# A change to a kernel

A Trainium2 kernel in raw Bass. Each change is traced through the code before it is run; then its result is given, and at the end why.

## The inputs

From the reference program:

~~~python
D_MODEL = 2048
BATCH = 1
SEQ = 256
DEPTH = 1
DEC_BATCH = 8
DEC_SEQ = 4
PAST_LEN = 256
PAGE_SIZE = 128
N_HEADS = 16
HEAD_DIM = 64
D_ATTN = N_HEADS * HEAD_DIM
D_CONV = 1024
CONV_W = 3
D_FF = ((8 * D_MODEL // 3 + 255) // 256) * 256
Q_BLOCK = 128
RMS_EPS = 1e-6
ATTN_SCALE = HEAD_DIM ** -0.5
FORGET_BIAS_INIT = 4.0
IN_SIZES = (D_ATTN, D_ATTN, D_ATTN, N_HEADS, D_CONV, D_CONV, D_CONV, D_MODEL, D_MODEL)
N_IN = sum(IN_SIZES)
kernel_name = "fox_shortconv_gated_hybrid_step"
_drawn_inputs = setup_inputs
def setup_inputs(seed: int = 0) -> dict:
    key = jax.random.key(seed)
    ks = jax.random.split(key, 24)
    n_pages = PAST_LEN // PAGE_SIZE
    n_pool = (DEC_BATCH * n_pages * 5) // 4
    nrm = lambda k, shape, s=1.0: jax.random.normal(k, shape, jnp.float32) * s
    page_table = jax.random.permutation(ks[0], n_pool)[:DEC_BATCH * n_pages]
    page_table = page_table.reshape(DEC_BATCH, n_pages).astype(jnp.int32)
    return {
        "x_prompt": nrm(ks[1], (BATCH, SEQ, D_MODEL)),
        "x_sample": nrm(ks[2], (DEC_BATCH, DEC_SEQ, D_MODEL)),
        "cache_k": nrm(ks[3], (DEPTH, n_pool, PAGE_SIZE, N_HEADS, HEAD_DIM)),
        "cache_v": nrm(ks[4], (DEPTH, n_pool, PAGE_SIZE, N_HEADS, HEAD_DIM)),
        "cache_logf": jax.nn.log_sigmoid(FORGET_BIAS_INIT + nrm(ks[5], (DEPTH, n_pool, PAGE_SIZE, N_HEADS), 0.5)),
        "state_conv": nrm(ks[6], (DEPTH, DEC_BATCH, CONV_W - 1, D_CONV)),
        "page_table": page_table,
        "c_prompt": nrm(ks[7], (BATCH, D_MODEL)),
        "c_sample": nrm(ks[8], (DEC_BATCH, D_MODEL)),
        "w_ada": nrm(ks[9], (DEPTH, D_MODEL, 6 * D_MODEL), 0.5 * D_MODEL ** -0.5),
        "b_ada": nrm(ks[10], (DEPTH, 6 * D_MODEL), 0.02),
        "g_pre1": 1.0 + nrm(ks[11], (DEPTH, D_MODEL), 0.02),
        "w_in": nrm(ks[12], (DEPTH, D_MODEL, N_IN), D_MODEL ** -0.5),
        "b_f": FORGET_BIAS_INIT + nrm(ks[13], (DEPTH, N_HEADS), 0.5),
        "w_conv": nrm(ks[14], (DEPTH, CONV_W, D_CONV), CONV_W ** -0.5),
        "w_oa": nrm(ks[15], (DEPTH, D_ATTN, D_MODEL), D_ATTN ** -0.5),
        "w_ob": nrm(ks[16], (DEPTH, D_CONV, D_MODEL), D_CONV ** -0.5),
        "w_o": nrm(ks[17], (DEPTH, D_MODEL, D_MODEL), D_MODEL ** -0.5),
        "g_post1": 1.0 + nrm(ks[18], (DEPTH, D_MODEL), 0.02),
        "g_pre2": 1.0 + nrm(ks[19], (DEPTH, D_MODEL), 0.02),
        "w_ffn_in": nrm(ks[20], (DEPTH, D_MODEL, 2 * D_FF), D_MODEL ** -0.5),
        "w_ffn_out": nrm(ks[21], (DEPTH, D_FF, D_MODEL), D_FF ** -0.5),
        "g_post2": 1.0 + nrm(ks[22], (DEPTH, D_MODEL), 0.02),
    }
def setup_inputs(seed=0):
    import zlib
    import numpy as np
    out = dict(_drawn_inputs(seed))
    spreads = {}
    factors = {'cache_logf': 8.0, 'g_post1': 8.0, 'g_pre2': 23.221, 'g_post2': 33.091}
    for name, (base, spread) in spreads.items():
        noise = np.random.default_rng([zlib.crc32(name.encode()), seed]).standard_normal(out[name].shape)
        drawn = base * np.exp(spread * noise) if base else spread * noise
        out[name] = __import__('jax').numpy.asarray(drawn.astype(out[name].dtype))
    for name, factor in factors.items():
        out[name] = (out[name] * factor).astype(out[name].dtype)
    return out
~~~

## The kernel

This version passes the check below. Parts that the changes do not touch are left out, as marked.

~~~python
from contextlib import ExitStack, contextmanager
import numpy as np
import concourse.bass as bass
import concourse.mybir as mybir
from concourse.alu_op_type import AluOpType as ALU
F32 = mybir.dt.float32
F32R = mybir.dt.float32r
I32 = mybir.dt.int32
ACT = mybir.ActivationFunctionType
AX = mybir.AxisListType
P = 128
EPS = 1e-6
MASKED = -1e30
RAW = 4
SPLIT = 2
SK = 4
SN = 512
MT = SN // P
class Own:
    def __init__(self, eng, sem):
        self.eng, self.sem, self.n, self.turn = eng, sem, 0, 0
    def mark(self, ins):
        ins.then_inc(self.sem, 1)
        self.n += 1
# ... lines 25 to 27 left out
    def wait(self, n=None):
# ... lines 29 to 38 left out
def layer(nc, x_prompt, x_sample, cache_k, cache_v, cache_logf, state_conv, page_table, c_prompt,
# ... lines 40 to 42 left out
    _, TP, D = x_prompt.shape
    SB, ST, _ = x_sample.shape
    TS = SB * ST
    NT = TP + TS
    _, POOL, PAGE, H, DH = cache_k.shape
# ... lines 48 to 51 left out
    DFF = w_ffn_out.shape[1]
    KT = D // P
# ... lines 54 to 56 left out
    NC = 1 + SB
    NMOD = 6
    SCALE = DH ** -0.5
    PAST = NPG * PAGE
    assert PAGE == P and NPG == 2 and DH == 64 and TP == 2 * P and CW == 3 and KT == 16
    assert KA == 8 and KC == 8 and NT <= 512 and KF == 11 * SK and SB == 8 and ST == 4
    CQ, CK, CV = 0, DA, 2 * DA
    CF = 3 * DA
    CU = CF + H
    CB, CC = CU + DC, CU + 2 * DC
    CGA = CU + 3 * DC
# ... lines 68 to 75 stand in the diff
    N_O = N_MIX + MIXES * PER_MIX
    PER_O = KT // SK
    N_F1 = N_O + MIXES * PER_O
    F1S = DFF // SN
    PER_F1 = 2 * KT // SK
# ... lines 81 to 87 stand in the diff
    G_QKV = G_B1 + 1
    G_MIX = G_QKV + 3 * HALVES
    G_O = G_MIX + 4 * MIXES
# ... lines 91 to 93 left out
    BT = KT - MT
    R_PAGES = N_MIX // RAW
    PAGE_TURNS = SB // 2
    R_MIX = R_PAGES + NPG * PAGE_TURNS
# ... lines 98 to 105 stand in the diff
    A_QKV = A_B1 + 1
    ADA_MAIN = A_QKV + len(ADA_AT)
    O_ADA = 3
# ... lines 109 to 115 stand in the diff
    Q_X1 = Q_O + KT
    Q_F = Q_X1 + PIECES
    M_O = 0
# ... lines 119 to 124 left out
    ROW_BANK = (4, 5, 4, 5, 6, 7, 6, 7, 2, 3, 7, 2)
    KEYS = PAST + TS
    CT = KA // 2
    ctx = ExitStack()
    with ctx:
        def sem(name):
            return ctx.enter_context(nc.semaphore(name))
# ... lines 132 to 146 left out
        mods = place("mods", [P, NMOD * KT, NC])
        modA = place("modA", [P, KT, NC])
        modG = place("modG", [P, KT, NC])
        cT = place("cT", [P, KT, 32])
# ... lines 151 to 160 left out
        ada_sb = place("ada_sb", [P, SN])
        rstd = place("rstd", [P, NT])
        lfc = place("lfc", [P, SB, NPG, H], where=at[0] - -(-4 * NT // 32) * 32)
        raw = [place(f"raw{s}", [P, SK, SN]) for s in range(RAW)]
        off_split = at[0]
        w_hi, w_lo = zip(*[(place(f"w_hi{s}", [P, SK, SN], F32R), place(f"w_lo{s}", [P, SK, SN], F32R))
                           for s in range(SPLIT)])
        xT = place("xT", [P, KT, NT])
        off_act = at[0]
        a_hi = place("a_hi", [P, KT, NT], F32R)
        a_lo = place("a_lo", [P, KT, NT], F32R)
        R = at[0]
# ... lines 173 to 175 left out
        ada = [place(f"ada{s}", [P, SK, SN], where=R + s * SK * SN * 4) for s in range(RAW)]
# ... lines 177 to 192 left out
        xn = [place(f"xn{j}", [P, SK, NT], where=o_qkv + j * SK * NT * 4) for j in range(2)]
# ... lines 194 to 196 left out
        u_t = place("u_t", [P, MT, NT], where=o); o += MT * NT * 4
        conv = place("conv", [P, MT, NT], where=o); o += MT * NT * 4
        acc_C = place("acc_C", [P, MT, NT], where=o - MT * NT * 4)
        acc_B = place("acc_B", [P, MT, NT], where=tail)
        acc_u1 = place("acc_u1", [P, MT, NT], where=o_qkv + 3 * B_ACT8)
        acc_C1 = place("acc_C1", [P, MT, NT], where=o_qkv + 3 * B_ACT8 + MT * NT * 4)
        acc_half = (u_t, acc_C, acc_B, acc_u1, acc_C1)
# ... lines 204 to 218 left out
        after = place("after", [P, P], where=R + 3 * DA * 4 + TP * 4)
# ... lines 220 to 258 left out
        bank = [ctx.enter_context(nc.psum_tensor(f"bank{b}", [P, 512], F32)) for b in range(8)]
        s_c, s_rows, s_bf, s_x, s_wf, s_table, s_lfc = (sem(n) for n in (
            "c_in", "rows_in", "bf_in", "x_in", "wf_in", "table_in", "lfc_in"))
        raw_full = [sem(f"raw_full{s}") for s in range(RAW)]
        ada_full = [sem(f"ada_full{s}") for s in range(RAW)]
        ada_t_full = [sem(f"ada_t_full{s}") for s in range(RAW)]
        s_out, s_kout = sem("out_done"), sem("kout_done")
        raw_turn, mm_turn, ada_turn, bank_turn = (sem(n) for n in (
            "raw_turn", "mm_turn", "ada_turn", "bank_turn"))
        hi_done = sem("hi_done")
        act_hi, act_lo = sem("act_hi"), sem("act_lo")
        consts, c_sigm, c_silu, cT_ps, cT_ready = (sem(n) for n in (
            "consts", "c_sigm", "c_silu", "cT_ps", "cT_ready"))
        rows_ps, vec_ready, x_ps = sem("rows_ps"), sem("vec_ready"), sem("x_ps")
        ada_copied, ada_T, ada_mods = (sem(n) for n in ("ada_copied", "ada_T", "ada_mods"))
        sq_done, sqr_done, ms_ps, ms_done, root_done, x1_done, x1A_done, f_done = (sem(n) for n in (
# ... lines 275 to 281 stand in the diff
        wf_hi_done, wf_split = sem("wf_hi_done"), sem("wf_split")
        s_zout = sem("zout_done")
        fixed, cleared, pool_sel, sums_ready = (sem(n) for n in ("fixed", "cleared", "pool_sel", "sums_ready"))
        z_ready, z_ps, z_out = sem("z_ready"), sem("z_ps"), sem("z_out")
        z_made, y_made = sem("z_made"), sem("y_made")
        rowT_ps, rowT_a, rowT_d, suf_ps, suf_done, sufT_ps, sufT_done = (sem(n) for n in (
            "rowT_ps", "rowT_a", "rowT_d", "suf_ps", "suf_done", "sufT_ps", "sufT_done"))
        S_ps, S_max, S_exp, S_norm, PT_ps, PT_out, O_ps, O_hi, O_lo = (
            sem(n) for n in ("S_ps", "S_max", "S_exp", "S_norm", "PT_ps", "PT_out", "O_ps", "O_hi", "O_lo"))
        sK_ps, sK_a, sK_d, sK_new, sQ, sS_ps, sS_max, sS_exp, sS_norm, sP_ps, sP_out, sO_sb, sOT, sO_hi, sO_lo = (
            sem(n) for n in ("sK_ps", "sK_a", "sK_d", "sK_new", "sQ", "sS_ps", "sS_max", "sS_exp", "sS_norm",
                             "sP_ps", "sP_out", "sO_sb", "sOT", "sO_hi", "sO_lo"))
        page_used = sem("page_used")
        y_ps, y_out, y_out_d, s_yout = sem("y_ps"), sem("y_out"), sem("y_out_d"), sem("yout_done")
        own_act, own_dve, own_pool, own_sp = sem("own_act"), sem("own_dve"), sem("own_pool"), sem("own_sp")
        def slots(w):
# ... lines 298 to 305 stand in the diff
            if name == "k":
                return k_rows[0:min(P, NT - b * P), b, at_]
            return v_rows[half][:, b, :] if b < 2 else v_new[:, at_]
        def copy_row(eng, copy, n):
            dst = row_tile(n)
            eng.wait_ge(rowT_ps, n + 1)
            copy(dst, bank[ROW_BANK[n]][0:dst.shape[0], :]).then_inc((rowT_a, rowT_d)[n % 2], 1)
        def sample_out(e):
            rows = slice(DH * e, DH * e + DH)
            src = bank[6][rows, :].rearrange("p (r c x) -> p c r x", r=2, x=32)
# ... lines 316 to 320 left out
        def _(sp):
            def load_ada(m, s, src, ring=ada):
                sp.wait_ge(ada_turn, m + 1)
                sp.dma_start(ring[s][:, :, :], src).then_inc(ada_full[s], 16)
# ... lines 325 to 369 stand in the diff
                         for pg in range(NPG)]
                for kv, src in enumerate((cache_k, cache_v)):
                    slot = 2 * (s % 2) + kv
                    if s < 2:
                        sp.wait_ge(raw_turn, N_MIX + slot + 1)
                    elif kv == 0:
                        sp.wait_ge(sK_ps, 4 * (s - 1))
# ... lines 377 to 382 left out
            with sp.Fori(0, MIXES) as i:
                for t in range(PER_MIX):
# ... lines 385 to 388 left out
                    if t < 4:
                        src = wv_in[t, :, :, bass.ds(CGA + i * SN, SN)]
                    elif t < 6:
                        src = wv_oa[t - 4, :, :, bass.ds(i * SN, SN)]
                    elif t < 10:
                        src = wv_in[t - 6, :, :, bass.ds(CGB + i * SN, SN)]
                    else:
                        src = wv_ob[t - 10, :, :, bass.ds(i * SN, SN)]
                    if t in (4, 10):
                        sp.wait_ge(raw_turn, N_MIX + PER_MIX * i + t + 1)
                        sp.sem_inc(own_sp, 1)
                        sp.dma_start(raw[t % RAW][:, :, :], src).then_inc(raw_full[t % RAW], 16)
                    else:
                        load_w(N_MIX + PER_MIX * i + t, t % RAW, src)
            def load_o(i):
                for t in range(PER_O):
# ... lines 405 to 411 stand in the diff
                sp.wait_ge(m_done, MIXES + 1)
                load_group(ADA_MAIN + i, ada_o)
            load_o(O_ADA)
# ... lines 415 to 421 stand in the diff
                load_t(q)
            def load_f1(i, ga=None, first=False):
                for t in range(PER_F1):
                    col = (t // 4) * DFF + i * SN
                    load_w(N_F1 + PER_F1 * i + t, t % RAW, wv_f1[t % 4, :, :, bass.ds(col, SN)])
                    if first and t == 3:
                        for q in range(2, SK):
                            sp.wait_ge(ada_turn, SK * (ADA_T + 1) + q + 1)
# ... lines 430 to 441 left out
            for c in range(4):
                sp.wait_ge(y_out, 3 * c + 3 if c < 3 else 11)
                if c == 3:
                    sp.wait_ge(y_out_d, 1)
                cols = slice(SN * c, SN * c + SN)
                sp.dma_start(y_prompt[0].rearrange("(b p) n -> p b n", p=P)[:, :, cols], y_rows[:, 0:2, cols]).then_inc(s_yout, 16)
                sp.dma_start(y_sample.rearrange("s t n -> (s t) n")[:, cols], y_rows[0:TS, 2, cols]).then_inc(s_yout, 16)
# ... lines 449 to 455 stand in the diff
                        ada_transpose(between)
                    if inside is not None:
                        inside(mt)
# ... lines 459 to 481 stand in the diff
            pe.sem_inc(ada_turn, RAW)
            pe.sem_inc(ada_T, 1)
            def keep_warm(times, out=bank[6]):
                for _ in range(times):
                    pe.matmul(out[:, 0:TP], ones[:, 0:P], ones[:, 0:TP], start=True, stop=True)
# ... lines 487 to 489 left out
            for kt in range(KT):
                mm = pe.transpose(bank[6][:, NC * kt:NC * (kt + 1)], c_rows[:, kt * P:kt * P + P], ident[0:NC, 0:NC])
            mm.then_inc(cT_ps, 1)
            def turn_rows_in():
# ... lines 494 to 497 left out
                for kt in range(KC):
                    mm = pe.transpose(bank[5][:, 2 * P + 2 * SB * kt:2 * P + 2 * SB * (kt + 1)],
                                      st_rows[:, kt * P:kt * P + P], ident[0:2 * SB, 0:2 * SB])
                mm.then_inc(rows_ps, 1)
            def turn_x(kt):
                pe.wait_ge(s_x, 48)
                if kt >= 4:
                    pe.wait_ge(bank_turn, kt - 4 + 1)
                for b in range(3):
                    rows = min(P, NT - b * P)
                    mm = pe.transpose(bank[kt % 4][:, b * P:b * P + rows], x_rows[0:rows, b, kt * P:kt * P + P],
                                      ident[0:rows, 0:rows])
                mm.then_inc(x_ps, 1)
            def ada_group(g, ring=ada, late=0):
# ... lines 512 to 539 stand in the diff
                mm = pe.matmul(bank[7][:, b * P:b * P + rows], ones[0:rows, 0:P], diag[0:rows, b, 0:rows],
                               start=True, stop=True)
# ... lines 542 to 567 stand in the diff
                    ada_group(g, ring, late)
                if t == 3:
                    ada_transpose(g)
            for t in range(SK):
                product(N_B1 + t, t == 0, t == 3, G_B1, SK * t, a_hi, a_lo, t % SPLIT)
                ada_beside(A_B1, t, ada)
            pe.wait_ge(wf_split, 1)
            acc = bank[6][0:H, 0:NT]
            for kt in range(KT):
                pe.matmul(acc, wf_hi[:, kt, :], a_lo[:, kt, :], start=kt == 0, stop=False)
                pe.matmul(acc, wf_hi[:, kt, :], a_hi[:, kt, :], start=False, stop=False)
                mm = pe.matmul(acc, wf_lo[:, kt, :], a_hi[:, kt, :], start=False, stop=kt == KT - 1)
            mm.then_inc(f_ps, 1)
            def turn_z():
                pe.wait_ge(z_ready, 1)
                pe.wait_ge(f_z, 1)
                for kt in range(KC):
                    mm = pe.transpose(bank[6 + kt // 4][0:2 + 2 * SB, (kt % 4) * P:(kt % 4) * P + P],
                                      z_end[:, kt, :], ident[:, :])
                mm.then_inc(z_ps, 1)
            def turn_lf():
                pe.wait_ge(f_lf, 1)
                pe.wait_ge(z_out, 1)
                for b in range(3):
                    rows = min(P, NT - b * P)
                    mm = pe.transpose(bank[6][0:rows, H * b:H * b + H], lf[:, b * P:b * P + rows], ident[0:H, 0:H])
# ... lines 594 to 902 left out
        def _(act):
            own = Own(act, own_act)
            act.sem_inc(ada_copied, 1)
            def split_hi(n, s, use, buf):
                act.wait_ge(raw_full[s], 16 * use)
                act.wait_ge(mm_turn, MT * n + MT)
                nc.scalar.copy(w_hi[buf][:, :, :], raw[s][:, :, :]).then_inc(hi_done, 1)
# ... lines 910 to 921 left out
            nc.scalar.activation(c_sig[:, :, :], bank[6][:, 0:KT * NC].rearrange("p (k r) -> p k r", k=KT),
                                 ACT.Sigmoid).then_inc(c_sigm, 1)
# ... lines 924 to 939 stand in the diff
                    nc.scalar.copy(a_hi[:, k0 + a0:k0 + a0 + PIECE, TP:NT], xn[c % 2][:, a0:a0 + PIECE, TP:NT]
                                   ).then_inc(act_hi, 1)
# ... lines 942 to 953 left out
            def inverse_root(n, sums):
                act.wait_ge(ms_ps, sums)
                nc.scalar.activation(rstd[:, :], bank[7][:, 0:NT], ACT.Ln, scale=1.0 / D).then_inc(ms_done, 1)
# ... lines 957 to 999 stand in the diff
                if t == 2:
                    act.wait_ge(s_wf, 16)
                    nc.scalar.copy(wf_hi[:, :, :], wf[:, :, :]).then_inc(wf_hi_done, 1)
                if t == 3:
                    copy_ada(A_B1)
            split_round(ROUNDS + SK)
# ... lines 1006 to 1014 left out
            def evict(u, mt):
                n, t = N_QKV + u, u % PER_HALF
                dst = (qT, kT, vT)[t // 4][:, 4 * (u // PER_HALF) + mt, :]
# ... lines 1018 to 1282 left out
        def _(dve):
            own = Own(dve, own_dve)
            tt, ts, stt = nc.vector.tensor_tensor, nc.vector.tensor_scalar, nc.vector.scalar_tensor_tensor
            def split_lo(n, s, buf):
                dve.wait_ge(hi_done, n + 1)
                tt(w_lo[buf][:, :, :], raw[s][:, :, :], w_hi[buf][:, :, :].bitcast(F32),
                   ALU.subtract).then_inc(raw_turn, 1)
            def groups_done(n, mt):
                dve.wait_ge(mm_turn, MT * SPLIT + MT * n + mt + 1)
            def seqs(ap, kts):
                return ap.rearrange("p k (s t) -> p k s t", s=SB)
            def cond(tile, k0, kts):
                return tile[:, k0:k0 + kts, 1:NC].unsqueeze(3).broadcast_to([P, kts, SB, ST])
# ... lines 1296 to 1324 left out
            def first_root():
# ... lines 1326 to 1336 left out
                for b in range(3):
                    ins = ts(diag[:, b, :], ident[:, :], small[:, 6 + b:7 + b], None, ALU.mult)
                ins.then_inc(diag_done, 1)
            def first_rstd():
                dve.wait_ge(diag_ps, 1)
                nc.vector.tensor_copy(rstd[:, :], bank[7][:, 0:NT]).then_inc(rstd_ready, 1)
                dve.wait_ge(rstd_ready, 1)
            def inverse_root(n, sums):
                dve.wait_ge(ms_ps, sums)
                dve.wait_ge(ms_done, n)
                own.mark(ts(sq4[:, 1, :], bank[7][:, 0:NT], -0.5 / D, None, ALU.mult))
# ... lines 1348 to 1353 stand in the diff
                own.mark(tt(mods[:, lo_:hi_, :], mods[:, lo_:hi_, :],
                            bT[:, lo_:hi_].unsqueeze(2).broadcast_to([P, hi_ - lo_, NC]), ALU.add))
                own.wait()
            def scaled(dst, g0, part, plus, k0=0, k1=KT):
                own.mark(stt(dst[:, k0:k1, :], mods[:, part * KT + k0:part * KT + k1, :], plus,
                             vecT[:, g0 + k0:g0 + k1].unsqueeze(2).broadcast_to([P, k1 - k0, NC]), ALU.add, ALU.mult))
                own.wait()
            def split_act_lo(n, src, kt, hi, lo, kd):
# ... lines 1362 to 1406 stand in the diff
            for kt in range(KT):
# ... lines 1408 to 1448 stand in the diff
                                           st_T[:, :, :, :]))
            def make_z(half, u, C, n):
                dve.wait_ge(bank_turn, BT + MT * (G_UCB + n + 2))
                own.wait()
                for mt in range(MT):
                    kt = MT * half + mt
                    own.mark(tt(z_p[:, kt, CW - 1:CW - 1 + TP], C[:, mt, 0:TP], u[:, mt, 0:TP], ALU.mult))
                    own.mark(tt(z_s[:, kt, :, CW - 1:CW - 1 + ST], C[:, mt, TP:NT].rearrange("p (s t) -> p s t", s=SB),
                                u[:, mt, TP:NT].rearrange("p (s t) -> p s t", s=SB), ALU.mult))
                own.wait()
            def conv_taps(kt, mt, wc):
# ... lines 1460 to 1466 left out
                own.mark(ts(c_s, zs0, wc(0), None, ALU.mult))
                for tap in (1, 2):
                    zp, zs = z_at(tap)
                    own.wait()
                    own.mark(stt(c_p, zp, wc(tap), c_p, ALU.mult, ALU.add))
                    own.mark(stt(c_s, zs, wc(tap), c_s, ALU.mult, ALU.add))
# ... lines 1473 to 1503 stand in the diff
            add_ada(A_B1, A_B1)
            dve.wait_ge(s_bf, 16)
            dve.wait_ge(f_ps, 1)
            own.mark(ts(lfz[:, :], bank[6][0:H, 0:NT], bf[:, 0:1], None, ALU.add))
# ... lines 1508 to 1517 left out
            def copy_lf():
                dve.wait_ge(lfr_ps, 1)
                for b in range(3):
                    rows = min(P, NT - b * P)
                    ins = nc.vector.tensor_copy(lfr[0:rows, b, :], bank[6][0:rows, H * b:H * b + H])
# ... lines 1523 to 1918 left out
def kernel(**inputs):
# ... lines 1920 to 1927 left out
    B, T, D = arrays["in_x_prompt"].shape
    SB, ST, _ = arrays["in_x_sample"].shape
    L, _, _, H, DH = arrays["in_cache_k"].shape
    _, _, CP, DC = arrays["in_state_conv"].shape
# ... lines 1932 to 1938 left out
~~~

## The check

Each version is built for the chip and then run in the instruction-level simulator with its race detector on. The run must end, and the outputs must be finite and agree with the reference within bounds. A version can fail by a data race, a semaphore race, a deadlock, NaN or inf, wrong values, a read of memory that it has not written, or a refusal by the build. The simulator fills memory that was never written with NaN and refuses most reads of bytes that still belong to an earlier tile. The race detector takes semaphore waits and drains, with what follows from them, as order. Queue order serves between TensorE's matmuls and transposes, except in the row-tile case below; on another engine it does not order a compute instruction's write after an earlier compute instruction's read, whatever the distance. It also counts as data races, when nothing orders them, two engines on one PSUM bank and 32-partition quadrant, reads included; two matmuls from different row tiles of one tiling mode into one bank and quadrant; and two Pool instructions in which different Q7 cores both read or both write the same 16 partitions, the cores being counted from each operand's start partition. A wait on an engine's compute instruction covers its earlier compute instructions. Most reads of SBUF or PSUM bytes last written under another tensor's name are refused, padding included.

## Change 1, to the kernel above

~~~diff
--- before.py
+++ after.py
@@ -68,8 +68,10 @@
     CGB = CGA + D
     HALVES = DC // SN
     PER_HALF = 3 * KT // SK
+    HALF = SK // 2
+    EARLY = 4
     N_UCB = 0
-    N_QKV = N_UCB + HALVES * PER_HALF
+    N_QKV = N_UCB + EARLY + HALVES * PER_HALF
     N_MIX = N_QKV + HALVES * PER_HALF
     MIXES = D // SN
     PER_MIX = 2 * (KT // SK) + 2 * (KA // SK)
@@ -81,7 +83,7 @@
     N_F2 = N_F1 + F1S * PER_F1
     PER_F2 = 2 * (KF // SK)
     CUT = 5
-    ROUNDS = CUT * (KT // SK)
+    ROUNDS = EARLY + CUT * (KT // SK)
     N_B1 = N_UCB + ROUNDS
     G_UCB = 0
     G_B1 = G_UCB + ROUNDS
@@ -98,8 +100,9 @@
     R_O = R_MIX + MIXES * PER_MIX // RAW
     R_F1 = R_O + MIXES * PER_O // RAW
     R_F2 = R_F1 + F1S * PER_F1 // RAW
-    ADA_G = NMOD * D // SN
-    ADA_FIRST = 2 * D // SN
+    SPARE = 2
+    ADA_G = NMOD * D // SN + SPARE
+    ADA_FIRST = 2 * D // SN + SPARE
     ADA_AT = (0, 2, 5, 7, 10, 12, 15, 17)
     QKV = HALVES * PER_HALF
     A_B1 = ADA_FIRST
@@ -109,7 +112,7 @@
     ADA_T = ADA_MAIN + O_ADA
     ADA_F = ADA_T + 2
     F_ADA = ADA_G - ADA_F
-    assert ADA_FIRST == 2 * SK and F_ADA == 2 and ADA_T * SN == 5 * D
+    assert ADA_FIRST == 2 * SK + SPARE and F_ADA == 2 and (ADA_T - SPARE) * SN == 5 * D
     PIECE = 2
     PIECES = KT // PIECE
     Q_O = 0
@@ -275,7 +278,7 @@
             "sq_done", "sqr_done", "ms_ps", "ms_done", "root_done", "x1_done", "x1A_done", "f_done"))
         rstd_ready, eps_done = sem("rstd_ready"), sem("eps_done")
         sumsq_done, diag_done, diag_ps = sem("sumsq_done"), sem("diag_done"), sem("diag_ps")
-        x_upd = sem("x_upd")
+        x_upd, x_early, early_lo = sem("x_upd"), sem("x_early"), sem("early_lo")
         gate_done, m_done = sem("gate_done"), sem("m_done")
         f_ps, f_z, f_ln, f_lf, lfr_ps, lfr_done, cum_ps, cum_done = (sem(n) for n in (
             "f_ps", "f_z", "f_ln", "f_lf", "lfr_ps", "lfr_done", "cum_ps", "cum_done"))
@@ -298,8 +301,13 @@
             return w[0].rearrange("(q a p) n -> q p a n", a=SK, p=P)
         wv_ada, wv_in, wv_oa, wv_ob, wv_o, wv_f1, wv_f2 = map(
             slots, (w_ada, w_in, w_oa, w_ob, w_o, w_ffn_in, w_ffn_out))
+        wv_early = w_in[0, 0:SK * P, :].rearrange("(h a p) n -> h p a n", a=HALF, p=P)
         half_cols = {"q": CQ, "k": CK, "v": CV}
         round_cols = (CU, CC, CB, CU + SN, CC + SN)
+        def round_of(n):
+            if n < 2 * EARLY:
+                return n % EARLY, HALF * (n // EARLY), HALF
+            return (n - EARLY) % CUT, SK * ((n - EARLY) // CUT), SK
         def row_tile(n):
             name, half, b = ROWS[n]
             at_ = slice(512 * half, 512 * half + 512)
@@ -325,45 +333,61 @@
             def load_w(n, s, src):
                 sp.wait_ge(raw_turn, n + 1)
                 sp.dma_start(raw[s][:, :, :], src).then_inc(raw_full[s], 16)
-            def load_first(g):
-                col = (1 - g % 2) * D + (g // 2) * SN
-                for q in range(SK):
-                    load_ada(SK * g + q, q, wv_ada[q, :, :, col:col + SN])
+            def load_first(v):
+                if v < 2 * SPARE:
+                    col = (1 - v % 2) * D + v // 2 * (SN // 2)
+                    for q in range(SK):
+                        sp.wait_ge(ada_turn, SK * v + q + 1)
+                        sp.dma_start(ada[q][:, :, 0:SN // 2],
+                                     wv_ada[q, :, :, col:col + SN // 2]).then_inc(ada_full[q], 16)
+                else:
+                    col = (1 - v % 2) * D + (v - SPARE) // 2 * SN
+                    for q in range(SK):
+                        load_ada(SK * v + q, q, wv_ada[q, :, :, col:col + SN])
             def load_rounds(n0, n1):
                 for n in range(n0, n1):
-                    col = round_cols[n % CUT]
-                    load_w(N_UCB + n, n % RAW, wv_in[n // CUT, :, :, col:col + SN])
+                    c, k0, kn = round_of(n)
+                    cols = slice(round_cols[c], round_cols[c] + SN)
+                    if kn == SK:
+                        load_w(N_UCB + n, n % RAW, wv_in[k0 // SK, :, :, cols])
+                    else:
+                        sp.wait_ge(raw_turn, N_UCB + n + 1)
+                        sp.dma_start(raw[n % RAW][:, 0:kn, :],
+                                     wv_early[k0 // kn, :, :, cols]).then_inc(raw_full[n % RAW], 16)
             for b in range(2):
                 sp.dma_start(x_rows[:, b, :], x_prompt[0, b * P:b * P + P, :]).then_inc(s_x, 16)
             sp.dma_start(x_rows[0:TS, 2, :], x_sample.rearrange("s t n -> (s t) n")).then_inc(s_x, 16)
             load_first(0)
             load_rounds(0, 1)
             load_first(1)
-            load_rounds(1, 3)
+            load_rounds(1, 4)
             load_first(2)
-            load_rounds(3, 6)
             load_first(3)
-            load_rounds(6, 9)
+            load_rounds(4, 9)
             load_first(4)
-            load_rounds(9, 11)
+            load_rounds(9, 10)
             load_first(5)
-            load_rounds(11, 13)
+            load_rounds(10, 13)
             load_first(6)
             load_rounds(13, 15)
             load_first(7)
-            load_rounds(15, ROUNDS)
+            load_rounds(15, 17)
+            load_first(8)
+            load_rounds(17, 19)
+            load_first(9)
+            load_rounds(19, ROUNDS)
             for t in range(SK):
                 load_w(N_B1 + t, t % RAW, wv_in[t, :, :, CB + SN:CB + 2 * SN])
                 if t == 2:
                     for q in range(SK):
-                        load_ada(SK * A_B1 + q, q, wv_ada[q, :, :, A_B1 * SN:A_B1 * SN + SN])
+                        load_ada(SK * A_B1 + q, q, wv_ada[q, :, :, (A_B1 - SPARE) * SN:(A_B1 - SPARE + 1) * SN])
             for u in range(QKV):
                 col = half_cols["qkv"[u % PER_HALF // 4]] + u // PER_HALF * SN
                 load_w(N_QKV + u, u % RAW, wv_in[u % 4, :, :, col:col + SN])
                 if u - 1 in ADA_AT:
                     ga = A_QKV + ADA_AT.index(u - 1)
                     for q in range(SK):
-                        load_ada(SK * ga + q, q, wv_ada[q, :, :, ga * SN:ga * SN + SN])
+                        load_ada(SK * ga + q, q, wv_ada[q, :, :, (ga - SPARE) * SN:(ga - SPARE + 1) * SN])
             sp.wait_ge(s_table, 16)
             for s in range(SB):
                 pages = [sp.value_load(table[0:1, s * NPG + pg:s * NPG + pg + 1], min_val=0, max_val=POOL - 1)
@@ -405,7 +429,7 @@
                     load_w(N_O + PER_O * i + t, t, wv_o[t, :, :, bass.ds(i * SN, SN)])
             def load_group(ga, ring):
                 for q in range(SK):
-                    load_ada(SK * ga + q, q, wv_ada[q, :, :, bass.ds(ga * SN, SN)], ring)
+                    load_ada(SK * ga + q, q, wv_ada[q, :, :, bass.ds((ga - SPARE) * SN, SN)], ring)
             with sp.Fori(0, O_ADA) as i:
                 load_o(i)
                 sp.wait_ge(mm_turn, MT * (SPLIT + N_O))
@@ -415,7 +439,7 @@
             load_group(ADA_T, ada_o)
             def load_t(q):
                 sp.dma_start(ada_t[q][:, :, :],
-                             wv_ada[q, :, :, (ADA_T + 1) * SN:(ADA_T + 2) * SN]).then_inc(ada_t_full[q], 16)
+                             wv_ada[q, :, :, (ADA_T + 1 - SPARE) * SN:(ADA_T + 2 - SPARE) * SN]).then_inc(ada_t_full[q], 16)
             sp.wait_ge(act_hi, H_HI + 2 + 4)
             sp.wait_ge(act_lo, 6 + 4)
             for q in range(2):
@@ -449,7 +473,7 @@
             sp.wait_ge(s_yout, 16 * 8)
         @block.tensor
         def _(pe):
-            def product(n, first, last, G, kt0, hi, lo, buf, between=None, inside=None):
+            def product(n, first, last, G, kt0, hi, lo, buf, between=None, inside=None, tiles=SK):
                 pe.wait_ge(raw_turn, RAW + n + 1)
                 for mt in range(MT):
                     if mt == 2 and between is not None:
@@ -459,23 +483,24 @@
                     if first:
                         pe.wait_ge(bank_turn, BT + MT * G + mt + 1)
                     cols = slice(mt * P, mt * P + P)
-                    for a in range(SK):
+                    for a in range(tiles):
                         acc, kt = bank[mt][:, 0:NT], kt0 + a
                         pe.matmul(acc, w_hi[buf][:, a, cols], lo[:, kt, :], start=first and a == 0, stop=False)
                         pe.matmul(acc, w_hi[buf][:, a, cols], hi[:, kt, :], start=False, stop=False)
                         mm = pe.matmul(acc, w_lo[buf][:, a, cols], hi[:, kt, :], start=False,
-                                       stop=last and a == SK - 1)
+                                       stop=last and a == tiles - 1)
                     mm.then_inc(mm_turn, 1)
-            def ada_slot(q, use, ring=ada, full=ada_full):
+            def ada_slot(q, use, ring=ada, full=ada_full, cols=SN):
                 pe.wait_ge(full[q], 16 * use)
                 for a in range(SK):
-                    mm = pe.matmul(bank[4][32 * a:32 * a + 32, :], cT[:, SK * q + a, :], ring[q % len(ring)][:, a, :],
+                    mm = pe.matmul(bank[4][32 * a:32 * a + 32, 0:cols], cT[:, SK * q + a, :],
+                                   ring[q % len(ring)][:, a, 0:cols],
                                    start=q == 0, stop=q == SK - 1, tile_position=(0, 32 * a))
                 mm.then_inc(ada_turn, 1)
-            def ada_transpose(g):
+            def ada_transpose(g, tiles=MT):
                 pe.wait_ge(ada_copied, g + 2)
                 pe.wait_ge(ada_mods, g + 1)
-                for m in range(MT):
+                for m in range(tiles):
                     mm = pe.transpose(bank[5][:, m * P:m * P + P], ada_sb[:, m * P:m * P + P], ident[:, :])
                 mm.then_inc(ada_T, 1)
             pe.sem_inc(mm_turn, MT * SPLIT)
@@ -512,28 +537,32 @@
                 pe.wait_ge(ada_copied, g + 1)
                 for q in range(SK):
                     ada_slot(q, g + 1 - late, ring)
-            def round_product(n, between=None):
-                q = n // CUT
-                pe.wait_ge(act_lo, q + 1)
-                product(N_UCB + n, True, True, G_UCB + n, SK * q, a_hi, a_lo, n % SPLIT, between)
+            def round_product(n, between=None, inside=None):
+                c, k0, kn = round_of(n)
+                if n < EARLY:
+                    pe.wait_ge(early_lo, 1)
+                else:
+                    pe.wait_ge(act_lo, k0 // SK + 1)
+                product(N_UCB + n, True, True, G_UCB + n, k0, a_hi, a_lo, n % SPLIT, between, inside, kn)
+            def early_slot(q, v):
+                ada_slot(q, v + 1, cols=SN // 2)
             pe.wait_ge(cT_ready, 1)
             pe.wait_ge(ada_copied, 1)
             keep_warm(4)
             for kt in range(KT // 2):
                 turn_x(kt)
-            ada_slot(0, 1)
+            early_slot(0, 0)
             for kt in range(KT // 2, KT // 2 + 4):
                 turn_x(kt)
-            ada_slot(1, 1)
+            early_slot(1, 0)
             for kt in range(KT // 2 + 4, KT):
                 turn_x(kt)
             turn_rows_in()
-            ada_slot(2, 1)
+            early_slot(2, 0)
+            early_slot(3, 0)
             keep_warm(2)
-            ada_slot(3, 1)
-            keep_warm(1)
             pe.wait_ge(vec_ready, 1)
-            ada_transpose(0)
+            ada_transpose(0, HALF)
             pe.wait_ge(diag_done, 1)
             for b in range(3):
                 rows = min(P, NT - b * P)
@@ -542,26 +571,42 @@
             mm.then_inc(diag_ps, 1)
             pe.wait_ge(ada_copied, 2)
             for q in range(SK):
-                ada_slot(q, 2)
-                keep_warm(2 if q < SK - 1 else 1)
-            ada_transpose(1)
+                early_slot(q, 1)
+                keep_warm(1)
+            ada_transpose(1, HALF)
             keep_warm(6)
             round_product(0)
             round_product(1)
-            ada_group(2)
-            round_product(2, 2)
-            round_product(3)
-            ada_group(3)
-            round_product(4, 3)
+            pe.wait_ge(ada_copied, 3)
+            for q in range(SK):
+                early_slot(q, 2)
+            def fourth_visit(mt):
+                if mt == 3:
+                    ada_transpose(2, HALF)
+                    pe.wait_ge(ada_copied, 4)
+                    for q in range(SK):
+                        early_slot(q, 3)
+            round_product(2, None, fourth_visit)
+            def its_transposes(mt):
+                if mt == 1:
+                    ada_transpose(3, HALF)
+            round_product(3, None, its_transposes)
+            for n in range(EARLY, 2 * EARLY):
+                round_product(n)
+            ada_group(4)
+            round_product(2 * EARLY, 4)
+            ada_group(5)
+            ada_transpose(5)
             for c in (1, 2):
-                round_product(CUT * c)
-                ada_group(2 * c + 2)
-                round_product(CUT * c + 1, 2 * c + 2)
-                round_product(CUT * c + 2)
-                ada_group(2 * c + 3)
-                round_product(CUT * c + 3, 2 * c + 3)
-                round_product(CUT * c + 4)
-            for n in range(3 * CUT, ROUNDS):
+                n = EARLY + CUT * c
+                round_product(n)
+                ada_group(2 * c + 4)
+                round_product(n + 1, 2 * c + 4)
+                round_product(n + 2)
+                ada_group(2 * c + 5)
+                round_product(n + 3, 2 * c + 5)
+                round_product(n + 4)
+            for n in range(EARLY + 3 * CUT, ROUNDS):
                 round_product(n)
             def ada_beside(g, t, ring, late=0):
                 if t == 1:
@@ -924,16 +969,19 @@
             act.dma_start(bf[:, :], b_f[0].rearrange("(h a) -> h a", a=1)).then_inc(s_bf, 16)
             act.dma_start(table[0:1, :], page_table.rearrange("(a s) g -> a (s g)", a=1)).then_inc(s_table, 16)
             nc.scalar.preload_act_table_set("natural_log_exp_and_others")
-            def copy_ada(g):
+            def copy_ada(g, cols=SN):
                 act.wait_ge(ada_turn, RAW + SK * g + SK)
                 act.wait_ge(ada_T, g + 1)
-                nc.scalar.copy(ada_sb[:, :], bank[4][:, :]).then_inc(ada_copied, 1)
+                nc.scalar.copy(ada_sb[:, 0:cols], bank[4][:, 0:cols]).then_inc(ada_copied, 1)
             def split_act(src, kt, dst, kd, tiles=SK):
                 nc.scalar.copy(dst[:, kd:kd + tiles, :], src[:, bass.ds(kt, tiles), :]).then_inc(act_hi, 1)
-            def split_h(c):
+            def split_h(c, h=None):
                 k0 = SK * c
-                act.wait_ge(x_upd, c + 1)
-                for a0 in range(0, SK, PIECE):
+                if h == 0:
+                    act.wait_ge(x_early, 1)
+                else:
+                    act.wait_ge(x_upd, c + 1)
+                for a0 in range(0, SK, PIECE) if h is None else (PIECE * h,):
                     for a in range(a0, a0 + PIECE):
                         nc.scalar.activation(a_hi[:, k0 + a, 0:TP], xn[c % 2][:, a, 0:TP], ACT.Identity,
                                              bias=mods[:, k0 + a, 0:1])
@@ -957,43 +1005,53 @@
                 act.wait_ge(ms_done, n)
                 nc.scalar.activation(rstd[:, :], rstd[:, :], ACT.Exp, scale=-0.5).then_inc(root_done, 1)
             def split_round(n):
-                split_hi(N_UCB + n, n % RAW, n // RAW + 1, n % SPLIT)
-            def first_round(n, m0=0, m1=MT):
-                for mt in range(m0, m1):
+                if n >= 2 * EARLY:
+                    split_hi(N_UCB + n, n % RAW, n // RAW + 1, n % SPLIT)
+                    return
+                act.wait_ge(raw_full[n % RAW], 16 * (n // RAW + 1))
+                act.wait_ge(mm_turn, MT * (N_UCB + n) + MT)
+                nc.scalar.copy(w_hi[n % SPLIT][:, 0:HALF, :], raw[n % RAW][:, 0:HALF, :]).then_inc(hi_done, 1)
+            def first_round(n):
+                for mt in range(MT):
                     groups_done(N_UCB + n, mt)
-                    nc.scalar.copy(acc_half[n][:, mt, :], bank[mt][:, 0:NT]).then_inc(bank_turn, 1)
+                    nc.scalar.copy(acc_half[round_of(n)[0]][:, mt, :], bank[mt][:, 0:NT]).then_inc(bank_turn, 1)
             first_root()
-            copy_ada(0)
+            copy_ada(0, SN // 2)
             act.wait_ge(x_ps, KT)
             split_round(0)
-            copy_ada(1)
-            split_h(0)
+            copy_ada(1, SN // 2)
+            split_h(0, 0)
             split_round(1)
             first_round(0)
             split_round(2)
+            copy_ada(2, SN // 2)
             first_round(1)
-            copy_ada(2)
             split_round(3)
+            copy_ada(3, SN // 2)
             first_round(2)
+            split_h(0, 1)
             split_round(4)
             first_round(3)
-            copy_ada(3)
-            split_round(5)
-            first_round(4, 0, 2)
+            for n in range(5, 2 * EARLY + 1):
+                split_round(n)
+            copy_ada(4)
+            split_round(2 * EARLY + 1)
+            first_round(2 * EARLY)
+            copy_ada(5)
             split_h(1)
-            first_round(4, 2)
-            split_round(6)
+            split_round(2 * EARLY + 2)
             for c in (1, 2):
-                copy_ada(2 * c + 2)
-                split_round(CUT * c + 2)
-                split_round(CUT * c + 3)
-                copy_ada(2 * c + 3)
-                split_round(CUT * c + 4)
+                n = EARLY + CUT * c
+                copy_ada(2 * c + 4)
+                split_round(n + 2)
+                split_round(n + 3)
+                copy_ada(2 * c + 5)
+                split_round(n + 4)
                 split_h(c + 1)
-                split_round(CUT * c + 5)
-                split_round(CUT * c + 6)
+                split_round(n + 5)
+                split_round(n + 6)
             act.dma_start(wf[:, :, :], w_in[0, :, CF:CF + H].rearrange("(k p) n -> p k n", p=P)).then_inc(s_wf, 16)
-            for n in range(3 * CUT + 2, ROUNDS):
+            for n in range(EARLY + 3 * CUT + 2, ROUNDS):
                 split_round(n)
             for t in range(SK):
                 split_round(ROUNDS + t)
@@ -1348,6 +1406,7 @@
                 refine_root(n)
             def add_ada(n, g):
                 dve.wait_ge(ada_T, n + 2)
+                g = g - SPARE
                 src = bank[5][:, :].rearrange("p (m j r) -> p m r j", m=MT, j=4)[:, :, 0:NC, :]
                 nc.vector.tensor_reduce(mods[:, bass.ds(MT * g, MT), :], src, AX.X, ALU.add).then_inc(ada_mods, 1)
             def add_bias(lo_, hi_):
@@ -1362,45 +1421,60 @@
                 dve.wait_ge(act_hi, n + 1)
                 tt(lo[:, kd:kd + SK, :], src[:, bass.ds(kt, SK), :], hi[:, kd:kd + SK, :].bitcast(F32),
                    ALU.subtract).then_inc(act_lo, 1)
-            def prepare_scale(c):
-                k0 = SK * c
-                dve.wait_ge(ada_mods, 2 * c + 2)
-                add_bias(KT + k0, KT + k0 + SK)
-                scaled(modA, 0, 1, 1.0, k0, k0 + SK)
-                for a in range(SK):
-                    own.mark(stt(xn[c % 2][:, a, 0:TP], xT[:, k0 + a, 0:TP], modA[:, k0 + a, 0:1], rstd[:, 0:TP],
-                                 ALU.mult, ALU.mult))
-                v = xn[c % 2][:, :, TP:NT]
-                own.mark(tt(v, xT[:, k0:k0 + SK, TP:NT], rstd[:, TP:NT].unsqueeze(1).broadcast_to([P, SK, TS]),
+            def prepare_scale(visit, c, a0=0, a1=SK):
+                k0, k1 = SK * c + a0, SK * c + a1
+                dve.wait_ge(ada_mods, visit + 2)
+                add_bias(KT + k0, KT + k1)
+                scaled(modA, 0, 1, 1.0, k0, k1)
+                for a in range(a0, a1):
+                    own.mark(stt(xn[c % 2][:, a, 0:TP], xT[:, SK * c + a, 0:TP], modA[:, SK * c + a, 0:1],
+                                 rstd[:, 0:TP], ALU.mult, ALU.mult))
+                v = xn[c % 2][:, a0:a1, TP:NT]
+                own.mark(tt(v, xT[:, k0:k1, TP:NT], rstd[:, TP:NT].unsqueeze(1).broadcast_to([P, a1 - a0, TS]),
                             ALU.mult))
                 own.wait()
-                v = seqs(v, SK)
-                own.mark(tt(v, v, cond(modA, k0, SK), ALU.mult))
-            def prepare_shift(c):
+                v = seqs(v, a1 - a0)
+                own.mark(tt(v, v, cond(modA, k0, a1 - a0), ALU.mult))
+            def prepare_shift(visit, c, a0=0, a1=SK):
+                k0, k1 = SK * c + a0, SK * c + a1
+                dve.wait_ge(ada_mods, visit + 2)
+                add_bias(k0, k1)
+                v = seqs(xn[c % 2][:, a0:a1, TP:NT], a1 - a0)
+                ins = tt(v, v, cond(mods, k0, a1 - a0), ALU.add)
+                if a1 < SK:
+                    ins.then_inc(x_early, 1)
+                    dve.wait_ge(x_early, 1)
+                else:
+                    ins.then_inc(x_upd, 1)
+                    dve.wait_ge(x_upd, c + 1)
+            def h_lo(c, h=None):
                 k0 = SK * c
-                dve.wait_ge(ada_mods, 2 * c + 3)
-                add_bias(k0, k0 + SK)
-                v = seqs(xn[c % 2][:, :, TP:NT], SK)
-                tt(v, v, cond(mods, k0, SK), ALU.add).then_inc(x_upd, 1)
-                dve.wait_ge(x_upd, c + 1)
-            def h_lo(c):
-                k0 = SK * c
-                for a0 in range(0, SK, PIECE):
+                for a0 in range(0, SK, PIECE) if h is None else (PIECE * h,):
                     dve.wait_ge(act_hi, (SK * c + a0) // PIECE + 1)
                     for a in range(a0, a0 + PIECE):
                         stt(a_lo[:, k0 + a, 0:TP], xn[c % 2][:, a, 0:TP], mods[:, k0 + a, 0:1],
                             a_hi[:, k0 + a, 0:TP].bitcast(F32), ALU.add, ALU.subtract)
                     ins = tt(a_lo[:, k0 + a0:k0 + a0 + PIECE, TP:NT], xn[c % 2][:, a0:a0 + PIECE, TP:NT],
                              a_hi[:, k0 + a0:k0 + a0 + PIECE, TP:NT].bitcast(F32), ALU.subtract)
-                ins.then_inc(act_lo, 1)
-            def add_first(n):
-                add_ada(n, n // 2 + SK * (1 - n % 2))
+                ins.then_inc(early_lo if h == 0 else act_lo, 1)
+            def add_first(v):
+                add_ada(v, SPARE + (v - SPARE) // 2 + SK * (1 - v % 2))
+            def add_early(v):
+                dve.wait_ge(ada_T, v + 2)
+                src = bank[5][:, 0:HALF * P].rearrange("p (m j r) -> p m r j", m=HALF, j=4)[:, :, 0:NC, :]
+                k0 = KT * (1 - v % 2) + v // 2 * HALF
+                nc.vector.tensor_reduce(mods[:, k0:k0 + HALF, :], src, AX.X, ALU.add).then_inc(ada_mods, 1)
             def split_round(n):
-                split_lo(N_UCB + n, n % RAW, n % SPLIT)
+                if n >= 2 * EARLY:
+                    split_lo(N_UCB + n, n % RAW, n % SPLIT)
+                    return
+                dve.wait_ge(hi_done, N_UCB + n + 1)
+                tt(w_lo[n % SPLIT][:, 0:HALF, :], raw[n % RAW][:, 0:HALF, :],
+                   w_hi[n % SPLIT][:, 0:HALF, :].bitcast(F32), ALU.subtract).then_inc(raw_turn, 1)
             def later_round(n):
-                dst = acc_half[n % CUT]
-                if n == CUT:
-                    dve.wait_ge(bank_turn, BT + MT * (G_UCB + CUT + 1))
+                dst = acc_half[round_of(n)[0]]
+                if n in (EARLY, 2 * EARLY + 1):
+                    dve.wait_ge(bank_turn, BT + MT * (G_UCB + n + 1))
                 for mt in range(MT):
                     groups_done(N_UCB + n, mt)
                     tt(dst[:, mt, :], bank[mt][:, 0:NT], dst[:, mt, :], ALU.add).then_inc(bank_turn, 1)
@@ -1408,41 +1482,52 @@
                 copy_x(kt)
             first_root()
             copy_rows_in()
-            add_first(0)
+            add_early(0)
             first_rstd()
-            prepare_scale(0)
+            prepare_scale(0, 0, 0, HALF)
             split_round(0)
-            add_first(1)
-            prepare_shift(0)
-            h_lo(0)
+            add_early(1)
+            prepare_shift(1, 0, 0, HALF)
+            h_lo(0, 0)
             split_round(1)
             split_round(2)
+            add_early(2)
+            prepare_scale(2, 0, HALF, SK)
             split_round(3)
-            add_first(2)
-            prepare_scale(1)
-            split_round(4)
-            split_round(5)
-            add_first(3)
-            prepare_shift(1)
+            add_early(3)
+            prepare_shift(3, 0, HALF, SK)
+            h_lo(0, 1)
+            for n in range(EARLY, 2 * EARLY):
+                split_round(n)
+                if n > EARLY:
+                    later_round(n - 1)
+            split_round(2 * EARLY)
+            later_round(2 * EARLY - 1)
+            add_first(4)
+            prepare_scale(4, 1)
+            split_round(2 * EARLY + 1)
+            add_first(5)
+            prepare_shift(5, 1)
             h_lo(1)
-            split_round(6)
-            later_round(5)
+            split_round(2 * EARLY + 2)
+            later_round(2 * EARLY + 1)
             for c in (1, 2):
-                split_round(CUT * c + 2)
-                later_round(CUT * c + 1)
-                add_first(2 * c + 2)
-                split_round(CUT * c + 3)
-                prepare_scale(c + 1)
-                later_round(CUT * c + 2)
-                split_round(CUT * c + 4)
-                add_first(2 * c + 3)
-                prepare_shift(c + 1)
-                later_round(CUT * c + 3)
+                n = EARLY + CUT * c
+                split_round(n + 2)
+                later_round(n + 1)
+                add_first(2 * c + 4)
+                split_round(n + 3)
+                prepare_scale(2 * c + 4, c + 1)
+                later_round(n + 2)
+                split_round(n + 4)
+                add_first(2 * c + 5)
+                prepare_shift(2 * c + 5, c + 1)
+                later_round(n + 3)
                 h_lo(c + 1)
-                split_round(CUT * c + 5)
-                later_round(CUT * c + 4)
-                split_round(CUT * c + 6)
-                later_round(CUT * c + 5)
+                split_round(n + 5)
+                later_round(n + 4)
+                split_round(n + 6)
+                later_round(n + 5)
             dve.wait_ge(act_lo, 4)
             own.mark(nc.vector.memset(z_p[:, :, 0:CW - 1], 0.0))
             own.mark(nc.vector.tensor_copy(z_s[:, :, :, 0:CW - 1],
@@ -1473,31 +1558,32 @@
             def conv_tile(half, mt):
                 kt = MT * half + mt
                 conv_taps(bass.ds(kt, 1), mt, lambda tap: vecT[:, 4 * KT + tap * KC + kt:4 * KT + tap * KC + kt + 1])
-            split_round(17)
-            later_round(16)
-            split_round(18)
-            make_z(0, u_t, acc_C, 16)
-            later_round(17)
-            split_round(19)
-            later_round(18)
-            split_round(20)
-            later_round(19)
-            make_z(1, acc_u1, acc_C1, 19)
+            n = EARLY + 3 * CUT
+            split_round(n + 2)
+            later_round(n + 1)
+            split_round(n + 3)
+            make_z(0, u_t, acc_C, n + 1)
+            later_round(n + 2)
+            split_round(n + 4)
+            later_round(n + 3)
+            split_round(n + 5)
+            later_round(n + 4)
+            make_z(1, acc_u1, acc_C1, n + 4)
             dve.sem_inc(z_made, 1)
-            split_round(21)
+            split_round(n + 6)
             conv_tile(0, 0)
             conv_tile(0, 1)
-            split_round(22)
+            split_round(n + 7)
             conv_tile(0, 2)
             conv_tile(0, 3)
             own.wait()
-            split_round(23)
+            split_round(n + 8)
             for mt in range(MT):
                 own.mark(tt(yT[:, mt, :], acc_B[:, mt, :], conv[:, mt, :], ALU.mult))
             own.wait()
             dve.wait_ge(wf_hi_done, 1)
             tt(wf_lo[:, :, :], wf[:, :, :], wf_hi[:, :, :].bitcast(F32), ALU.subtract).then_inc(wf_split, 1)
-            split_round(24)
+            split_round(n + 9)
             own.mark(nc.vector.tensor_copy(z_end[:, :, 0:2], z_p[:, :, TP:TP + 2]))
             nc.vector.tensor_copy(z_end[:, :, 2:2 + 2 * SB].rearrange("p k (s t) -> p k s t", s=SB),
                                   z_s[:, :, :, ST:ST + 2]).then_inc(z_ready, 1)
~~~

### Trace

1. The diff, in order.
   - Constants: HALF=2 and EARLY=4. ROUNDS goes from 20 to 24, so N_B1=24, N_QKV=28, N_MIX=52, G_B1=24.
   - SPARE=2: ADA_FIRST=10, ADA_G=26. The assert changes with it.
   - Semaphores `x_early` and `early_lo` are new.
   - `wv_early` and `round_of` are new.
   - SP: half-width ada loads, half-depth raw loads, a new load order, and columns less SPARE.
   - PE: `product(tiles)`, `ada_slot(cols)`, `ada_transpose(tiles)` and a new visit order over banks 0-3, 4 and 5.
   - ACT: `copy_ada(cols)`, `split_h(c, h)`, half splits, `first_round` for 0-3 and 8.
   - DVE: `add_ada` less SPARE, `prepare_*` by part, `h_lo(c, h)`, `add_early`, `later_round` for 4-7 and 9 on, shifted tail.

2. Round indices. `round_of` gives n=0..3: c=n, k0=0, kn=2. n=4..7: c=n-4, k0=2, kn=2. n=8: c=4, k0=0, kn=4. n=9: c=0, k0=4. n=23: c=4, k0=12. Each of the first four columns gets k 0-1, 2-3, then 4-15, and column 4 gets 0-3, then the rest. `wv_early[k0 // kn]` picks block 0 or 1 of 256 rows, which matches. N_B1=24 and N_QKV=28 are multiples of 4, so `t % RAW` and `u % RAW` still name the right slot. Coverage is complete.

3. Ada indices. v=0..3 load columns D, 0, D+256 and 256. `add_early` writes mods from 16, 0, 18 and 2, two each. v=4 loads D+512, and `add_first(4)` passes g=7, less 2 gives 5: mods 20:24. v=9 loads 1536 and writes mods 12:16. A_B1=10 loads column 8*512=4096=2D. ADA_MAIN, from A_QKV=A_B1+1=11 (the A_QKV line is printed), is 19. ADA_T=22, and (22-2)*512=10240=5D. ADA_F=24 and F_ADA=2, so the assert holds. Only columns 0:256 of `ada_sb` and bank 5 are read on early visits, and those are written first.

4. Does PE read activations too early? Rounds 0-3 wait `early_lo` 1, and `h_lo(0, 0)` waited `act_hi` 1 before it. Rounds 4-7 use `k0 // SK + 1` = 1 of `act_lo`, given by `h_lo(0, 1)` after `act_hi` 2. The operands are a_hi and a_lo 0:2, then 2:4. ACT's `split_h(0, 0)` waits `x_early`, and (0, 1) waits `x_upd` 1. Both are sound, and DVE waits on the same semaphores before its own reads of xn.

5. Do ada buffers get overwritten? Visit 3 slots wait `ada_copied` 4, which is initial 1 plus copies 0, 1 and 2. `ada_transpose(3, HALF)` waits copied 5 and mods 4. `copy_ada(3)` waits `ada_T` 4, transpose 2. Banks 4 and 5 and `ada_sb` each have their release.

6. Can the new order deadlock? SP load_first(3) waits for the visit 2 slots, which follow product 1, and raw 0-3 are already loaded. ACT `copy_ada(3)` waits for visit 3, inside product 2 at mt=3. That needs `first_round(1)`, issued earlier on ACT, and copy 2, also earlier. `split_h(0, 1)` needs transpose 3, inside product 3 at mt=1. That needs DVE split 3, issued before `add_early(3)`, and `first_round(2)`, already issued. Product 4 needs `h_lo(0, 1)`, split 4 and `first_round(3)`, all reachable. Raw 8 needs split 4. Product 8 needs split 8 and `later_round(7)`. Product 9 needs `h_lo(1)`, which needs `copy_ada(5)` and the group after product 8. No cycle appears.

7. Tail. With n=19, DVE splits run 21..28 and later rounds 20..23. `make_z(0, ..., 20)` waits 12+4*22=100, equal to 16 x copies plus 4*21. The counts agree.

8. `bank_turn` is incremented by two engines. The 16 copies of x come first. Groups 0-3 are read by ACT (`first_round`), 4-7 by DVE (`later_round`), 8 by ACT and 9 to 23 by DVE. Each hand-over needs an order. From ACT to DVE at group 4, `if n in (EARLY, 2 * EARLY + 1): dve.wait_ge(bank_turn, BT + MT * (G_UCB + n + 1))` waits 12+20=32=16+16, all of ACT's increments. At group 9 it waits 52=16+36. Those two are closed.

9. From DVE to ACT at group 8: is there a like wait? `first_round` has only `groups_done(N_UCB + n, mt)`, on `mm_turn`. After group 6 the count is 16+28=44. DVE's add of (7, mt 0) makes 45. PE product 8, mt 0, waits BT+MT*8+0+1=45 and runs into bank 0, raising `mm_turn`. ACT then copies bank 0 and increments `bank_turn`. DVE's add of (7, mt 1) may still be outstanding. PE's wait for product 8, mt 1, is 46: the DVE increment can meet it, and so can ACT's (8, mt 0).

10. Does something else order `later_round(7)` before that ACT copy?
    - PE product 8 waits `raw_turn` 13, DVE `split_round(8)`, which is issued before `later_round(2 * EARLY - 1)`.
    - `ada_group(4)` waits `ada_copied` 5, copy 3 on ACT.
    - The between transposes at mt 2 wait `ada_copied` 6 and `ada_mods` 5. The latter is `add_early(3)`, long before later 7.
    - ACT's `copy_ada(4)` waits `ada_turn` and `ada_T` 5, both from PE.
    - ACT's `split_round(9)` waits `raw_full` and `mm_turn` 40, products up to 7 on PE, not their reads by DVE. The load of raw 9 waits `raw_turn` 10, split 5.

    DVE's next increment of anything these engines wait on, `add_first(4)`, follows later 7 and is waited on only afterwards. Nothing closes the hand-over.

11. Consequence. If ACT's increment supplies 46, PE starts product 8 in bank 1 with `start=True` while DVE has yet to read round 7 there. The Trainium skill's PSUM page says two engines on one bank and quadrant at once is a collision and asks for a semaphore guard by bank. The data hazard arises only through the ambiguous wait, so the semaphore race is the root and the first to be met. The old order had `first_round(0..4)` all on ACT, so no DVE-to-ACT hand-over followed the x copies. For the x copies, product 0 depends on `h_lo`, issued on DVE after all of them.

12. Forecast. The index arithmetic, ada visits, activation halves and progress all hold. The weak place is `bank_turn` between `later_round(7)` and `first_round(8)`, where unordered increments from DVE and ACT can both meet PE's waits. It stands in the synchronisation on every schedule, while the data race behind it needs an unfavourable timing. The expected failure is a semaphore race.

Verdict before the run: it fails with a semaphore race (chance of passing: 10 in 100).

### Result

The version failed with a semaphore race.

~~~text
SemaphoreRace: Activation (I-11119) increments semaphore 124:bank_turn from 48 to 49 and is not ordered after PE (I-1640)'s wait for it >= 46, which can be met by DVE (I-13014) (incremented it to 46) and also by this update: on hardware the wait may pass after either.
~~~

## Trying a fix

Steps 9 to 11 found this fault. PE's wait for 46 is product 8, mt 1; DVE's 46 is `later_round(7)`, mt 1; Activation's 48 to 49 is `first_round(8)`, mt 0. Activation must wait for 12+36=48 before group 8, mirroring the existing DVE hand-over waits.

~~~diff
--- before.py
+++ after.py
@@ -1013,4 +1013,6 @@
                 nc.scalar.copy(w_hi[n % SPLIT][:, 0:HALF, :], raw[n % RAW][:, 0:HALF, :]).then_inc(hi_done, 1)
             def first_round(n):
+                if n == 2 * EARLY:
+                    act.wait_ge(bank_turn, BT + MT * (G_UCB + n + 1))
                 for mt in range(MT):
                     groups_done(N_UCB + n, mt)
~~~

At 48 all sixteen x copies and groups 0 to 7 are counted, so every Activation increment for group 8 follows each DVE increment before it. Progress holds: `later_round(7)` needs PE's product 7 and precedes `add_first(4)` on DVE, so it needs nothing that Activation issues after the new wait. DVE still waits for 52 at group 9. The main risk is a second fault that the first message hid, perhaps in left-out lines. Chance of passing: 85 in 100.

The patched version passed the check.

The pass confirms that the added wait closes the race and that the check finds nothing behind it; the patched version was not run on a chip. The patch cures the fault. It gives up the overlap of Activation's group 8 copies with DVE's last reads of group 7, and holds Activation's later work behind them. The same wait on PE, before product 8, would also order the hand-over, but would hold PE.

## Why change 1 failed

A count says how many increments have come, not from which engine, so an increment that a wait does not count, but that could meet it in place of a counted one, must be ordered after that wait, or after the increments that the wait counts. PE's progress gave no such order here. Before the change ACT evicted the first five groups and DVE followed behind a wait.

A chip could be harmed (not run): a bank refilled while the round before is unread gives lost sums, or a collision.

The trace in hindsight. The forecast was right. Step 9 decided it, and step 10 tested the other waits between the engines. Recounted, 44, 45, 46, 32, 52, 40 and 100 hold. Step 11 goes too far where it says that in the old order no DVE-to-ACT hand-over followed the x copies: the ACT block also holds `evict`, for the QKV groups, whose body is left out and which likely comes after DVE's later rounds, so the remark is sure only for the groups of the rounds. Step 11's remark on the x copies rests on the left-out body of `copy_x`. The data hazard in step 11 has the same root, and the patched version's wait for 48 removes it. The pass of the patched version also agrees with steps 2 to 7, which found the indices, ada visits and progress sound.

To carry over. When a change makes engines take turns incrementing one counting semaphore, check every hand-over in both directions: each increment of the next engine must be ordered after every wait that does not count it but that it could meet in place of a counted one, or after the increments which that wait counts. A wait on the PE's progress gives neither when the PE may get that far before its own waits for the rest of the previous engine's increments.
